# RWKV and retention mixing, routed experts and final normalisation over 2048 tokens

A Trainium2 kernel in Tile, and a series of changes to it. Each change is traced through the code, then its result is given.

The kernel mixes 2048 tokens of width 1024 through RWKV and retention heads, leaves the residual rows in `h_d`, and routes each token to experts held in 32 slots. The expert phase runs in stages: weight chunks land in `raw` tiles, `chunk` splits each into a high and a low half in `hl`, and Tensor multiplies them with gathered rows or with the hidden values made from them. `add_rows` accumulates the weighted results into `h_d` by indirect DMA, with 128 rows per slot and 64 more for even slots; rows past that are handled under `tc.If(nov > 0)`. A last loop loads `h_d` by 128-row tiles, normalises them with `gfb` and stores them to `out`. Inside `tc.manual_schedule(engines=MS)` Tensor, Activation, Vector and Pool keep the written order, while the framework adds the semaphores that accesses to pool tiles require.

## The kernel

This version passes the check below. Parts that the changes do not touch are left out, as marked.

~~~python
import math
from contextlib import ExitStack
import numpy as np
import concourse.bass as bass
import concourse.tile as tile
from concourse import mybir
F32 = mybir.dt.float32
F32R = mybir.dt.float32r
BF16 = mybir.dt.bfloat16
I32 = mybir.dt.int32
AF = mybir.ActivationFunctionType
ALU = mybir.AluOpType
AX = mybir.AxisListType
PSUM = bass.MemoryType.PSUM
DRAM = bass.MemoryType.DRAM
S = 2048
TS = 2176
D = 1024
G = 512
NG = S // G
SG = 256
C0 = math.exp(-0.5)
LOS = 4
ADL, NXS = (0, 1), 0
SB = 1
YB, TB, HB = (2, 1), 1, 12
PRI, PRW, PRF, PRC, PRO = 2000, 10000, 9000, 10000, 0
PB = (2,) * 6 + (1,) * 4
XPL = (1, 3, 5)
NAH = 0
NFS = 6
FB = (2, 2, 2, 2, 2, 2, 2, 1, 1)
NRAW, NSP = 8, ((4, 0, 0), (4, 0, 0), (4, 0, 0))
SPLITS = ("av ap av vp", "av ap av av", "av ap av av")
N2 = 16
def more(e):
    return e < 32 and e % 2 == 0
PRP, PRQ, PRN, PRA, PRM, PRT = 2000, 7000, 8, 6, 0, 0
RSC = 128.0 ** -0.5
PC = {"mu": (0, 14), "w0": (14, 4), "a0": (18, 4), "k_k": (22, 4), "k_a": (26, 4), "r_k": (30, 4),
      "gn": (34, 4), "rgn": (38, 4)}
CC = {}
def _const_blob():
    p = np.arange(128)
    parts = []
    def add(name, a):
        a = np.asarray(a, np.float32).reshape(128, -1)
        off = sum(x.shape[1] for x in parts)
        CC[name] = (off, a.shape[1])
        parts.append(a)
    same = (p[:, None] // 64 == p[None, :] // 64).astype(np.float32)
    add("ident", np.eye(128))
# ... lines 53 to 58 left out
    m, n = p[:, None], p[None, :]
    add("scanm", np.broadcast_to((np.arange(128) % 64 != 0).astype(np.float32)[None], (128, 128)))
    cst = np.ascontiguousarray(np.concatenate(parts, 1))
    parts.clear()
    dm = []
    for h in range(4):
        e = np.exp(lg[h] * np.abs(n - m))
        dm.append(np.where((m // 64) <= (n // 64), e, 0.0) * RSC)
    add("dmask", np.concatenate(dm, 1))
    add("qdec", np.stack([np.exp(lg[h] * (p + 1.0)) * RSC for h in range(4)], 1))
# ... lines 69 to 71 left out
def _xident():
    xi = np.zeros((4, 32, 8, 32), np.float32)
    for q in range(4):
        for r in range(8):
            xi[q, :, r, 4 * r + q] = 1.0
    return xi.reshape(128, 8, 32)
def _const_blob2():
    p = np.arange(128)
    off, parts = {}, []
    def add(name, a):
        a = np.asarray(a, np.float32)
        off[name] = (sum(x.shape[1] for x in parts), a.shape[1])
        parts.append(a)
    add("ident", np.eye(128))
    add("tris", (p[:, None] < p[None, :]))
    add("ones", np.ones((128, 128)))
    add("tokv", np.arange(16)[None, :] * 128 + p[:, None])
    row = lambda a: np.broadcast_to(np.asarray(a, np.float32)[None], (128, len(a)))
    add("i4", row(np.arange(4)))
    add("i8", row(np.arange(8)))
# ... lines 92 to 95 left out
SPARE = np.tile((S + np.arange(TS) % 128).astype(np.float32).reshape(16, -1), (8, 1))
def _rope_tables():
    half = 64
    inv = np.float32(10000.0) ** (-(np.arange(half, dtype=np.float32)) / np.float32(half))
    inv = (10000.0 ** (-np.arange(half, dtype=np.float64) / half)).astype(np.float32)
    ang = (np.arange(S, dtype=np.float32)[None, :] * inv[:, None]).astype(np.float32)
    c, s = np.cos(ang.astype(np.float64)), np.sin(ang.astype(np.float64))
    return (np.concatenate([c, c], 0).astype(np.float32), np.concatenate([s, -s], 0).astype(np.float32))
def build(tc, A, out, dbg=None, phases=3):
    nc = tc.nc
    V, SC, GP, PE, SY = nc.vector, nc.scalar, nc.gpsimd, nc.tensor, nc.sync
    es = ExitStack()
    dram = es.enter_context(tc.tile_pool(name="dram", bufs=1, space=DRAM))
    pf_d = dram.tile([22, 128, S], F32, name="pf_d")
    mx_d = dram.tile([8, 128, S], F32, name="mx_d")
    h_d = dram.tile([S + 128, D], F32, name="h_d")
    xt_d = dram.tile([S, D], F32, name="xt_d")
    tab_d = dram.tile([32 * TS, 1], F32, name="tab_d")
    tw_d = dram.tile([32 * TS, 1], F32, name="tw_d")
    nl_d = dram.tile([16, 32, 32, 32], F32, name="nl_d")
    xl_d = dram.tile([16, 32, 32, 32], F32, name="xl_d")
    def mk(lab):
        if dbg is not None:
            dbg.setdefault("marks", []).append((lab, int(nc.get_next_instruction_name()[2:])))
    def mm(o, l, r, start=True, stop=True):
        PE.matmul(o, l, r, start=start, stop=stop)
    def rsqrt(pool, v, n, tag):
        y = pool.tile([128, n], F32, name=f"rs_y{n}", tag=f"rsy{n}")
        t = pool.tile([128, n], F32, name=f"rs_t{n}", tag=f"rst{n}")
        hx = pool.tile([128, n], F32, name=f"rs_h{n}", tag=f"rsh{n}")
        V.tensor_scalar(y.bitcast(I32), v.bitcast(I32), 1, None, op0=ALU.arith_shift_right)
        V.tensor_scalar(y.bitcast(I32), y.bitcast(I32), -1.0, float(0x5F3759DF), op0=ALU.mult, op1=ALU.add)
        V.tensor_scalar(hx, v, -0.5, None, op0=ALU.mult)
        for _ in range(3):
            V.tensor_tensor(t, y, y, op=ALU.mult)
            V.tensor_tensor(t, t, hx, op=ALU.mult)
            V.scalar_tensor_tensor(y, t, 1.5, y, op0=ALU.add, op1=ALU.mult)
        return y
    def split_w(hl, raw):
        SC.copy(hl[:, 0], raw)
        V.tensor_tensor(hl[:, 1], raw, hl[:, 0].bitcast(F32), op=ALU.subtract)
    def split_ps(ps, dst_h, dst_l):
        SC.copy(dst_h, ps)
        V.tensor_tensor(dst_l, ps, dst_h.bitcast(F32), op=ALU.subtract)
    rw, ga = ExitStack(), ExitStack()
    def opener(stack, side):
        return lambda n, b, **kw: stack.enter_context(tc.tile_pool(name=n, bufs=b, side=side, reuse_waits="tile", **kw))
    lp, gp = opener(rw, "left"), opener(ga, "right")
    tr, rp, sm, cp = lp("tr", 8), lp("rp", 1), lp("sm", 2), lp("cp", 1)
    pb, pr, py, pz = lp("pb", 2, space=PSUM), lp("pr", 1, space=PSUM), lp("py", 1, space=PSUM), lp("pz", 1, space=PSUM)
# ... lines 146 to 148 left out
    if True:
        cst = cp.tile([128, CST.shape[1]], F32, name="cst")
        SY.dma_start(cst, A["cst"])
        csg = gc.tile([128, CSG.shape[1]], F32, name="csg")
        SY.dma_start(csg, A["csg"])
        def cc(n, t=cst):
            o, w = CC[n]
            return t[:, o:o + w]
        ident, blk2, sel2, maskp = cc("ident"), cc("blk2"), cc("sel2"), cc("maskp")
        scanm, dmask, qdec, kdec = cc("scanm"), cc("dmask", csg), cc("qdec", csg), cc("kdec", csg)
        pcol = cp.tile([128, 42], F32, name="pcol")
        SY.dma_start(pcol, A["pcol"])
        def pcl(n, i):
            o, _ = PC[n]
            return pcol[:, o + i:o + i + 1]
        def pcr(n):
            o, w = PC[n]
            return pcol[:, o:o + w]
        pd = cp.tile([128, 14 + 4 * 4], F32, name="pd")
# ... lines 168 to 173 left out
        hrg = cp.tile([128, 4], F32, name="hrg")
        V.tensor_scalar(hrg, pcr("rgn"), 0.5, None, op0=ALU.mult)
        hrk = cp.tile([128, 4], F32, name="hrk")
        V.tensor_scalar(hrk, pcr("r_k"), 0.5, None, op0=ALU.mult)
        lw = cp.tile([128, 512], F32, name="lw")
        SY.dma_start(lw, A["gup"])
        g1c = cp.tile([128, 8], F32, name="g1c")
        SY.dma_start(g1c, A["g1c"])
        prevc = cp.tile([128, 14], F32, name="prevc")
        V.memset(prevc, 0.0)
        epsn = cp.tile([128, 1], F32, name="epsn")
        V.memset(epsn, 1e-6)
        sbd = cp.tile([128, 4, 128], F32, name="sbd")
        V.memset(sbd, 0.0)
        srt = gc.tile([128, 4, 128], F32, name="srt")
        V.memset(srt, 0.0)
        inv_ = [cp.tile([128, 4, 2, 128], F32, name=f"inv{i}") for i in range(2)]
        for b_ in inv_:
            GP.memset(b_, 0.0)
        mbd = cp.tile([128, 4, 128], F32, name="mbd")
        GP.memset(mbd, 0.0)
        wbd = cp.tile([128, 4, 128], F32, name="wbd")
        GP.memset(wbd, 0.0)
        def soon():
            return tc.high_priority(offset=PRI)
        def wchunk(src):
            raw = wr.tile([128, 512], F32, name="wraw")
            SY.dma_start(raw, src)
            hl = wh.tile([128, 2, 512], F32R, name="whl")
            with soon():
                SC.copy(hl[:, 0], raw)
                V.tensor_tensor(hl[:, 1], raw, hl[:, 0].bitcast(F32), op=ALU.subtract)
            return hl
        def gemm_fm(i, nT):
            ps = pj.tile([128, 512], F32, name="pj")
            for kh in range(2):
                hl = wchunk(A["win"][i, :, kh * 512:(kh + 1) * 512])
                for k in range(4):
                    wa, wb = (hl[:, z, k * 128:(k + 1) * 128] for z in range(2))
                    n = nT[kh * 4 + k]
                    mm(ps, wa, n[:, 0], kh + k == 0, False)
                    mm(ps, wa, n[:, 1], False, False)
                    mm(ps, wb, n[:, 0], False, kh == 1 and k == 3)
            return ps
        def gemm_v(i, nT):
            ps = [pj.tile([128, 2, 256], F32, name="pj") for _ in range(2)]
            for kh in range(4):
                hl = wchunk(A["wv"][i, kh // 2, :, (kh % 2) * 512:(kh % 2 + 1) * 512])
                for q in range(2):
                    for z in range(2):
                        sl = slice((q * 2 + z) * 128, (q * 2 + z + 1) * 128)
                        for k in range(2):
                            wa, wb = (hl[:, y, k * 256:(k + 1) * 256] for y in range(2))
                            n = nT[kh * 2 + k]
                            mm(ps[q][:, z], n[:, 0, sl], wa, z + k + kh == 0, False)
                            mm(ps[q][:, z], n[:, 1, sl], wa, False, False)
                            mm(ps[q][:, z], n[:, 0, sl], wb, False, z == 1 and k == 1 and kh == 3)
            return ps
        XN = {}
        def norm_a(g):
            ss = sm.tile([128, 4, 2], F32, name="ss1")
            for tt in range(4):
                r0 = g * G + tt * 128
                if g == 0:
                    xr = ntp.tile([128, 2, 512], F32, name=f"nT{tt}")
                    SY.dma_start(xr.rearrange("p z c -> p (z c)"), A["x"][r0:r0 + 128, :])
                for hf in range(2):
                    if g == 0:
                        xt = xr[:, hf]
                    else:
                        xt = ev.tile([128, 512], F32, name="ev")
# ... lines 245 to 247 left out
            for k in range(8):
                xs.append(xp.tile([128, 512], F32, name=f"x{k}"))
                SY.dma_start(xs[k], A["xt"][k * 128:(k + 1) * 128, g * G:(g + 1) * G])
            v = sm.tile([128, 4], F32, name="v1")
# ... lines 252 to 254 left out
        def norm_b(g):
            (xs, rs), nT = XN.pop(g), []
            ps = pj.tile([128, 512], F32, name="pj")
            for tt in range(4):
                mm(ps[:, tt * 128:(tt + 1) * 128], rs[:, tt:tt + 1].to_broadcast([128, 128]), ident, tt == 0, tt == 3)
            rsb = ev.tile([128, 512], F32, name="ev")
            with soon():
                SC.copy(rsb, ps)
            for k in range(8):
                n = ntp.tile([128, 2, 512], F32R, name=f"nT{k}")
# ... lines 265 to 271 left out
        def lora(g, fo):
            x2 = wh.tile([128, 2, 512], F32R, name="whl")
# ... lines 274 to 277 left out
            def job(j, f):
                if f == 0:
                    W[j] = wchunk(A["lora"][j])
                ps = pj.tile([128, 512], F32, name="pj")
                for z in range(2):
                    mm(ps, W[j][:, z, f * 128:(f + 1) * 128], x2[:, j], z == 0, z == 1)
                t = xp.tile([128, 512], F32, name=f"x{j * 4 + f}")
                SC.activation(t, ps, AF.Tanh, bias=(ha0 if j else hw0)[:, f:f + 1], scale=0.5)
                if j == 0:
                    GP.tensor_scalar(t, t, 0.5, 0.5, op0=ALU.mult, op1=ALU.add)
                SY.dma_start(pf_d[14 + j * 4 + f, :, g * G:(g + 1) * G], t)
            for i in range(8):
                job(i // 4, i % 4)
        def rwkv_proj(g, nT):
            for ti in (12, 13, 4, 5, 6, 7, 0, 1, 2, 3, 8, 9, 10, 11):
# ... lines 293 to 295 left out
                fo = ev.tile([128, 512], F32, name="ev")
# ... lines 297 to 310 left out
        def head_center(y, nh, hd, eps, sq):
            y3 = y.rearrange("p (h d) -> p h d", h=nh)
            s1 = sm.tile([128, nh], F32, name=f"hs{nh}", tag=f"hs{nh}")
            V.tensor_reduce(s1, y3, axis=AX.X, op=ALU.add)
            V.tensor_scalar(s1, s1, -1.0 / hd, None, op0=ALU.mult)
            GP.tensor_tensor(y3, y3, s1[:, :, None].to_broadcast([128, nh, hd]), op=ALU.add)
            SC.activation(sq, y, AF.Square)
            v1 = sm.tile([128, nh], F32, name=f"hv{nh}", tag=f"hv{nh}")
            V.tensor_reduce(v1, sq.rearrange("p (h d) -> p h d", h=nh), axis=AX.X, op=ALU.add)
            V.tensor_scalar(v1, v1, 1.0 / hd, eps, op0=ALU.mult, op1=ALU.add)
            rs = rsqrt(sm, v1, nh, "hn")
            GP.tensor_tensor(y3, y3, rs[:, :, None].to_broadcast([128, nh, hd]), op=ALU.mult)
        ST, FN = {}, {}
        def rwkv_prep(u):
            t0 = u * 128
            mk(f'prep{u}')
            ar = rp.tile([128, 4, 2, 128], F32, name="ar", bufs=2)
            pt = rp.tile([128, 4, 2, 2, 128], F32, name="pt", bufs=2)
            bkt = rp.tile([128, 2, 512], F32, name="bkt", bufs=2)
            uv = rp.tile([128, 2, 512], F32, name="uv", bufs=2)
            bon = rp.tile([128, 4, 128], F32, name="bon", bufs=3)
            wc = rp.tile([128, 4, 2], F32, name="wc", bufs=2)
            def tmp(tag="tr", **kw):
                return tr.tile([128, 512], F32, name=tag, tag=tag, **kw)
            f3 = lambda x: x.rearrange("p (f t) -> p f t", f=4)
            c8 = lambda x: x.rearrange("p (c t) -> p c t", t=64)
            lg = tr.tile([128, 128], F32, name="lg", bufs=3)
# ... lines 338 to 350 left out
            pss = pb.tile([128, 8], F32, name="pb")
            for i in range(4):
                mm(pss, f3(kk2)[:, i], sel2[:, i * 8:(i + 1) * 8], i == 0, i == 3)
            inv8 = sm.tile([128, 8], F32, name="inv8")
# ... lines 355 to 357 left out
            psi = pb.tile([128, 4, 128], F32, name="pb")
# ... lines 359 to 366 left out
            bk = tr.tile([128, 8, 128], F32, name="bk", bufs=1)
# ... lines 368 to 380 left out
            psb = pb.tile([128, 4, 128], F32, name="pb")
            mm(psb.rearrange("p f t -> p (f t)"), blk2, rt)
            V.tensor_tensor(bon, psb, f3(vt), op=ALU.mult)
            psv = pb.tile([128, 512], F32, name="pb")
# ... lines 385 to 393 left out
            for i in range(0, 4, 2):
                psp = [pb.tile([128, 4, 128], F32, name="pb") for _ in range(2)]
# ... lines 396 to 404 left out
                pst = pb.tile([128, 2, 2, 128], F32, name="pb")
# ... lines 406 to 414 left out
            ln = rp.tile([128, 32, 32], F32, name="ln")
            xl = rp.tile([128, 8, 32], F32, name="xl")
            tm = rp.tile([128, 80], F32, name="tm")
# ... lines 418 to 429 left out
        def rwkv_inv(u):
# ... lines 431 to 434 left out
            t1s = rp.tile([128, 4, 32], F32, name="t1s")
            t2s = rp.tile([128, 4, 32], F32, name="t2s")
# ... lines 437 to 444 left out
            ps = py.tile([128, 3, 4, 32], F32, name="psi")
# ... lines 446 to 457 left out
        def rwkv_chain(u):
# ... lines 459 to 461 left out
            for c in range(2):
                psr = pr.tile([128, 8, 64], F32, name="psr")
# ... lines 464 to 467 left out
                rs_ = rp.tile([128, 4, 64], F32, name="rs_")
# ... lines 469 to 471 left out
                if c == 0:
                    yt = tr.tile([128, 512], F32, name="yt", bufs=2)
                SC.copy(yt[c * 64:c * 64 + 64], psr[64:128].rearrange("p h v -> p (h v)"))
                psu = pz.tile([128, 4, 64], F32, name="psz")
# ... lines 476 to 480 left out
                pss_ = pz.tile([128, 4, 128], F32, name="psz")
# ... lines 482 to 487 left out
                psy = [q.tile([128, 4, 64], F32, name=n)[0:64] for q, n in ((pz, "psz"), (pr, "psr"))]
# ... lines 489 to 496 left out
        def rwkv_fin(u):
# ... lines 498 to 501 left out
            head_center(yt, 8, 64, 64e-5, py.tile([128, 512], F32, name="psi"))
            psn = py.tile([128, 4, 128], F32, name="psi")
# ... lines 504 to 508 left out
            psg = py.tile([128, 4, 128], F32, name="psi")
# ... lines 510 to 513 left out
        VT = {}
        def ret_head(g, h, nT, cs_t, sn_t):
            def rope(ps, nm):
                t1 = rk.tile([128, 512], F32, name=nm)
                t_2 = ev.tile([128, 512], F32, name="ev")
                with soon():
                    V.tensor_tensor(t1, ps, cs_t, op=ALU.mult)
                    V.tensor_tensor(t_2[0:64], ps[64:128], sn_t[64:128], op=ALU.mult)
                    V.tensor_tensor(t_2[64:128], ps[0:64], sn_t[0:64], op=ALU.mult)
                GP.tensor_tensor(t1, t1, t_2, op=ALU.add)
                return t1
            kT = rope(gemm_fm(4 + h, nT), "kT")
            qT = rope(gemm_fm(h, nT), "qT")
            gs = rk.tile([128, 512], F32, name="gs")
# ... lines 528 to 531 left out
            if h % 2 == 0:
                vtm = gc.tile([128, 4, 256], F32, name="vtm")
# ... lines 534 to 542 left out
        def core(g, h, kT, qT, gs, vtm):
# ... lines 544 to 546 left out
            pst = pk.tile([128, 4, 128], F32, name=pkn)
            for b in range(4):
                PE.transpose(pst[:, b], kT[:, b * 128:(b + 1) * 128], ident)
            ktm = rc.tile([128, 4, 128], F32, name="rc")
            SC.activation(ktm, pst, AF.Copy, scale=kdec[:, h:h + 1])
            pss = pk.tile([128, 4, 128], F32, name=pkn)
# ... lines 553 to 555 left out
            sT = rc.tile([128, 4, 128], F32, name="rc")
            V.tensor_tensor(sT, pss, dmask[:, None, h * 128:(h + 1) * 128].to_broadcast([128, 4, 128]), op=ALU.mult)
            psk = pk.tile([128, 4, 128], F32, name=pkn)
            for b in range(4):
                mm(psk[:, b], ktm[:, b], vtm[:, b, vs], b == 0, b == 3)
            sb = rc.tile([128, 4, 128], F32, name="rc")
# ... lines 562 to 565 left out
            psy = pk.tile([128, 512], F32, name=pkn)
# ... lines 567 to 569 left out
            y = rc.tile([128, 512], F32, name="rc")
            SC.activation(y, psy, AF.Copy, scale=qdec[:, h:h + 1])
            psy = pk.tile([128, 512], F32, name=pkn)
# ... lines 573 to 575 left out
            head_center(y, 4, 128, 1e-5, pk.tile([128, 512], F32, name=pkn))
            psn = pk.tile([128, 512], F32, name=pkn)
            for b in range(4):
                PE.transpose(psn[:, b * 128:(b + 1) * 128], y[:, b * 128:(b + 1) * 128], ident)
            mo = rc.tile([128, 512], F32, name="rc")
# ... lines 581 to 583 left out
        for g in range(NG):
# ... lines 585 to 608 left out
            cs_t = gc.tile([128, 512], F32, name="cs_t")
            sn_t = gc.tile([128, 512], F32, name="sn_t")
# ... lines 611 to 623 left out
    if True:
        ct = k2.tile([128, CST2.shape[1]], F32, name="ct")
# ... lines 626 to 629 left out
        g2b = k2.tile([128, D], F32, name="g2b")
        SY.dma_start(g2b, A["g2"].broadcast_to([128, D]))
        wrt = k2.tile([128, 8, 36], F32, name="wrt")
        SY.dma_start(wrt, A["wr"])
        brt = k2.tile([128, 36], F32, name="brt")
        SY.dma_start(brt, A["br"].broadcast_to([128, 36]))
        wgt = k2.tile([128, 16, 2], F32, name="wgt")
        base = k2.tile([128, 32], F32, name="base")
        V.tensor_copy(base, eoff)
        g2c = k2.tile([128, 8], F32, name="g2c")
        SY.dma_start(g2c, A["g2c"])
        V.tensor_tensor(wrt, wrt, g2c[:, :, None].to_broadcast([128, 8, 36]), op=ALU.mult)
        fill = hxp.tile([128, 2, TS // 16], F32, name="w4")
# ... lines 643 to 648 left out
        wo = [(wop7 if k == 7 else wop).tile([128, 2, 1024], F32R, name=f"wo{k}") for k in range(8)]
        for k in range(7, -1, -1):
            for hf in range(2):
                raw = mrp.tile([128, 512], F32, name="mraw")
# ... lines 653 to 655 left out
        def w4(t):
            return rwp.tile([128, D], F32, name="raw") if t >= PRN else hxp.tile([128, D], F32, name="w4")
        def tile2(t):
            r0 = t * 128
            mT = []
            for z in range(1, -1, -1):
                raw = mrp.tile([128, 512], F32, name="mraw").rearrange("p (k t) -> p k t", k=4)
                SY.dma_start(raw, mx_d[z * 4:z * 4 + 4, :, r0:r0 + 128].rearrange("k p t -> p k t"))
                m = mtp.tile([128, 2, 4, 128], F32R, name="mT")
# ... lines 665 to 668 left out
            ps = [accr.tile([128, 512], F32, name="acc") for _ in range(2)]
# ... lines 670 to 681 left out
        def post(tiles):
            t0, n = tiles[0][0], len(tiles)
            ss = s2.tile([128, 2, 2], F32, name="ss")[:, 0:n]
            psl = tpp.tile([128, n, 36], F32, name="tp")
            for q, (t, hx) in enumerate(tiles):
                xT = []
                for hf in range(2):
                    ps = accl.tile([128, 4, 128], F32, name="acc") if t >= PRA else tpp.tile([128, 4, 128], F32, name="tp")
                    for k in range(4):
                        PE.transpose(ps[:, k], hx[:, (hf * 4 + k) * 128:(hf * 4 + k + 1) * 128], ident)
                    xT.append(xhp.tile([128, 4, 128], F32, name="xh"))
                    SC.copy(xT[hf], ps)
                for hf in range(2):
                    sq = xhp.tile([128, 512], BF16, name="sq", bufs=1)
# ... lines 696 to 699 left out
            def sm_(nm, *shape, dt=F32, **kw):
                return s2.tile([128, 2, *shape], dt, name=nm, **kw)[:, 0:n]
            def over(x, m):
                return x[:, :, None].to_broadcast([128, n, m])
            def row(x, m):
                return x[:, None, :].to_broadcast([128, n, m])
# ... lines 706 to 712 left out
            def first(val, m_, iot, nm):
                m = sm_(nm + "m")
                V.tensor_reduce(m, val, axis=AX.X, op=ALU.max)
                eq = sm_(nm + "e", m_)
                V.tensor_tensor(eq, val, over(m, m_), op=ALU.is_equal)
                V.scalar_tensor_tensor(eq, eq, -64.0, row(iot, m_), op0=ALU.mult, op1=ALU.add)
                i = sm_(nm + "i")
                V.tensor_reduce(i, eq, axis=AX.X, op=ALU.min)
                V.tensor_tensor(eq, eq, over(i, m_), op=ALU.is_equal)
                return m, eq
# ... lines 723 to 735 left out
            oh = s2.tile([128, 2, 2, 32], F32, name="oh", bufs=1)[:, :, 0:n]
# ... lines 737 to 741 left out
            psc = tpp.tile([128, n + 1, 32], F32, name="tp")
# ... lines 743 to 748 left out
            sl = s2.tile([128, 2, 2], F32, name="sl")[:, :, 0:n]
# ... lines 750 to 752 left out
            si = s2.tile([128, 2, 2], I32, name="si")[:, :, 0:n]
# ... lines 754 to 789 left out
        ET = mybir.EngineType
        MS = {ET.PE, ET.Activation, ET.DVE, ET.Pool}
# ... lines 792 to 800 left out
        xbs = [xbp.tile([128 - 64 * i, D], F32, name=f"xb{i}") for i in range(2)]
        hd1 = xbp.tile([64, 512], F32, name="hd1")
        for t in (*xbs, hd1):
            GP.memset(t, 0.0)
        RAW, LD, LAST, EX = [], [], [], {}
        def raw_load(e, w, c):
            raw = rwp.tile([128, D], F32, name="raw")
# ... lines 808 to 814 left out
            if LD:
                tc.add_manual_dep(ld.ins, LD.pop().ins.name, mybir.DependencyInfo(
                    mybir.DependencyClass.Sync, mybir.DependencyReason.DATA))
            RAW.append(raw)
        def chunk(hi, lo):
            raw = RAW.pop(0)
            hl = hlp.tile([128, 2, 1024], F32R, name="hl")
            (SC.copy if hi is SC else hi.tensor_copy)(hl[:, 0], raw)
            lo.tensor_tensor(hl[:, 1], raw, hl[:, 0].bitcast(F32), op=ALU.subtract)
            return hl
        SPL = [[(V if a == "v" else SC, GP if b == "p" else V) for a, b in p.split()] for p in SPLITS]
# ... lines 826 to 829 left out
        SRC = [(si, c, (*st, c)) for si, st in enumerate(stages) for c in range(4)]
        CH = {si: [] for si in range(len(stages))}
        NL = [0, 0]
        def loads(n):
            while NL[0] < min(n, len(SRC)):
                raw_load(*SRC[NL[0]][2])
                NL[0] += 1
        def splits(n, first=False):
            for _ in range(n):
                if NL[1] < len(SRC):
                    si, c, _s = SRC[NL[1]]
                    CH[si].append(chunk(*((SC, V) if first else SPL[stages[si][1]][c])))
                    NL[1] += 1
                    if not first:
                        loads(NL[1] + NRAW)
        loads(NRAW)
        splits(NFS, True)
        first.close()
        mk("tab")
        V.tensor_tensor(base, base, eoff, op=ALU.subtract)
        cnb, id32 = base[0:32], ident[0:32, 0:32]
        key = k2.tile([32, 32], F32, name="key")
        V.scalar_tensor_tensor(key, cnb, 32.0, i32[0:32], op0=ALU.mult, op1=ALU.subtract)
        V.memset(key[:, 0:1], 3.0e5)
        sq32 = k2.tile([32, 32], F32, name="sq32")
        V.tensor_tensor(sq32, key, id32, op=ALU.mult)
        rk_ = k2.tile([32, 2], F32, name="rk_")
        V.tensor_reduce(rk_[:, 0:1], sq32, axis=AX.X, op=ALU.add)
        V.tensor_scalar(sq32, key, rk_[:, 0:1], None, op0=ALU.is_gt)
        V.tensor_reduce(rk_[:, 1:2], sq32, axis=AX.X, op=ALU.add)
        V.tensor_scalar(sq32[:, 0:1], rk_[:, 1:2], float(N2) - 0.5, -31.0, op0=ALU.is_gt, op1=ALU.mult)
        V.scalar_tensor_tensor(rk_[:, 0:1], rk_[:, 1:2], 2.0, sq32[:, 0:1], op0=ALU.mult, op1=ALU.add)
        perm = k2.tile([32, 32], F32, name="perm")
        V.tensor_scalar(perm, i32[0:32], rk_[:, 0:1], None, op0=ALU.is_equal)
        pso = tpp.tile([1, 2, 32], F32, name="tp")
        mm(pso[:, 0], tokv[0:32, 0:1], perm, True, False)
        mm(pso[:, 1], rk_[:, 1:2], id32, False, True)
        odi = k2.tile([1, 32], I32, name="odi")
        V.tensor_copy(odi, pso[:, 0])
        rkr = k2.tile([1, 32], F32, name="rkr")
        V.tensor_copy(rkr, pso[:, 1])
        tb, tw = ([k2.tile([32, 128 - 64 * b], F32, name=f"{n}{b}") for b in range(2)] for n in ("tb", "tw"))
# ... lines 872 to 874 left out
        def placed(x, dt, nm):
            m = x.shape[1]
            ps = tpp.tile([m, 32], F32, name="tp")
            mm(ps, x, perm)
            y = k2.tile([m, 32], dt, name=nm)
            V.tensor_copy(y, ps)
            return y
        ti = [placed(tb[b], I32, f"ti{b}") for b in range(2)]
        ws = [placed(tw[b], F32, f"ws{b}") for b in range(2)]
        cnt = k2.tile([1, 4, 32], F32, name="cnt")
# ... lines 885 to 891 left out
        cni = k2.tile([1, 2, 32], I32, name="cni")
        V.tensor_copy(cni, cnt[:, 2:4])
        anyf = k2.tile([1, 1], F32, name="anyf")
        V.tensor_reduce(anyf, cnt[:, 2], axis=AX.X, op=ALU.add)
        anyi = k2.tile([1, 1], I32, name="anyi")
        V.tensor_copy(anyi, anyf)
        ET = mybir.EngineType
        TP, XT = [tpp.tile([128, 512], F32, name="tp") for _ in range(2)], {}
        for p_ in TP:
            V.memset(p_, 0.0)
        def tp():
            TP.reverse()
            return TP[0]
        def gather(b, e):
            return GP.indirect_dma_start(out=xbs[b], out_offset=None, in_=xt_d,
                                         in_offset=bass.IndirectOffsetOnAxis(ap=ti[b][:, e:e + 1], axis=0),
                                         bounds_check=S - 1, oob_is_err=False)
        def turn(e, hf):
            if hf == 0:
                XT[0, e] = xtp.tile([128, 2, 8, 128], F32R, name="xT0", bufs=2)
            xT = XT[0, e]
            ps = tp().rearrange("p (k t) -> p k t", k=4)
            hs = slice(hf * 4, hf * 4 + 4)
            for k in range(4):
                PE.transpose(ps[:, k], xbs[0][:, (hf * 4 + k) * 128:(hf * 4 + k + 1) * 128], ident)
            split_ps(ps, xT[:, 0, hs], xT[:, 1, hs])
        def turn64(src, n, nm, pool, **kw):
            xT = pool.tile([128, n, 128], F32R, name=nm, **kw)
            ps = tp().rearrange("p (k t) -> p k t", t=64)[:, 0:n]
            for k in range(n):
                PE.transpose(ps[:, k], src[:, k * 128:(k + 1) * 128], ident[0:64, 0:64])
            split_ps(ps, xT[:, :, 0:64], xT[:, :, 64:128])
            return xT
        def turn1(e):
            XT[1, e] = turn64(xbs[1], 8, "xT1", xtp, bufs=1)
            if more(e + 2):
                gather(1, e + 2)
        PS, HT, HD = {}, {}, []
        def pair(ps, lhs, hl, wa_of, nk):
            for k in range(nk):
                wa, wb = wa_of(hl, k)
                if k == 0:
                    mm(ps, lhs[:, k], wa, True, False)
                mm(ps[0:64], lhs[:, k, 0:64], wb, False, False)
                if k:
                    mm(ps, lhs[:, k], wa, False, k == nk - 1)
        def w_in(hl, k):
            return (hl[k // 2][:, z, (k % 2) * 512:(k % 2 + 1) * 512] for z in range(2))
        def w_dn(n):
            return lambda hl, k: (hl[k][:, z, n * 512:(n + 1) * 512] for z in range(2))
        def mms(st, hl, pss, half):
            e, w = st
            n = 4 if w < 2 else 2
            for k in range(half * n, half * n + n):
                first, last = k == 0, k == 2 * n - 1
                if w < 2:
                    wa, wb = w_in(hl, k)
                    xT = XT[0, e]
                    mm(pss[0], xT[:, 0, k], wa, first, False)
                    mm(pss[0], xT[:, 1, k], wa, False, False)
                    mm(pss[0], xT[:, 0, k], wb, False, last)
                else:
                    hT = HT[2 * e]
                    for n_ in range(2):
                        wa, wb = w_dn(n_)(hl, k)
                        mm(pss[n_], hT[:, 0, k], wa, first, False)
                        mm(pss[n_], hT[:, 1, k], wa, False, False)
                        mm(pss[n_], hT[:, 0, k], wb, False, last)
        def mms64(st, hl, pss):
            e, w = st
            if w < 2:
                pair(pss[0], XT[1, e], hl, w_in, 8)
            else:
                for n in range(2):
                    pair(pss[n], HT[2 * e + 1], hl, w_dn(n), 4)
        def rows64(ps, dst, w=None):
            t = tmp.tile([64, 512], F32, name="lo64")
            SC.copy(t, ps[64:128])
            if w is None:
                V.tensor_tensor(dst, ps[0:64], t, op=ALU.add)
            else:
                V.tensor_tensor(t, ps[0:64], t, op=ALU.add)
                SC.activation(dst, t, AF.Copy, scale=w)
        GT = {}
        def gate(e, b):
            pg = PS.pop((2 * e + b, 0))[0]
            if b == 0:
                GT[e] = hdp.tile([128, 512], F32, name="hd0")
                SC.activation(GT[e], pg, AF.Silu)
            else:
                rows64(pg, hd1)
                SC.activation(hd1, hd1, AF.Silu)
        def hidden(e, b):
            pu = PS.pop((2 * e + b, 1))[0]
            if b == 0:
                hd = GT.pop(e)
                V.tensor_tensor(hd, hd, pu, op=ALU.mult)
                HD.append((2 * e, hd))
            else:
                up = tmp.tile([64, 512], F32, name="up")
                rows64(pu, up)
                V.tensor_tensor(hd1, hd1, up, op=ALU.mult)
        def hidden_turn(i, hd):
            if i % 2 == 0:
                ps = tp().rearrange("p (k t) -> p k t", k=4)
                for k in range(4):
                    PE.transpose(ps[:, k], hd[:, k * 128:(k + 1) * 128], ident)
                HT[i] = htp.tile([128, 2, 4, 128], F32R, name="hT0")
                split_ps(ps, HT[i][:, 0], HT[i][:, 1])
            else:
                HT[i] = turn64(hd, 4, "hT1", htp)
        def result(e, b):
            pn = PS.pop((2 * e + b, 2))
            yo = yop.tile([64 if b else 128, D], F32, name=f"yo{b}", bufs=YB[b])
            for n in range(2):
                o, w = yo[:, n * 512:(n + 1) * 512], ws[b][:, e:e + 1]
                if b:
                    rows64(pn[n], o, w)
                else:
                    SC.activation(o, pn[n], AF.Copy, scale=w)
            HT.pop(2 * e + b)
            return yo
        def add_result(b, e, yo):
            add_rows(yo, ti[b][:, e:e + 1])
        def add_rows(y, idx):
            GP.indirect_dma_start(out=h_d, out_offset=bass.IndirectOffsetOnAxis(ap=idx, axis=0), in_=y, in_offset=None,
                                  bounds_check=S + 127, compute_op=ALU.add)
        ADD, SI = [], [0]
        def evict(st):
            e, w = st
            r = (gate, hidden, result)[w](e, 0)
            if w == 2:
                ADD.append((SI[0] + ADL[0], 0, e, r))
        def rest(st, hl):
            e, w = st
            if not more(e):
                return
            pz_ = PS[2 * e + 1, w]
            mms64(st, hl, pz_)
            r = (gate, hidden, result)[w](e, 1)
            if w == 1:
                HD.append((2 * e + 1, hd1))
            if w == 2:
                ADD.append((SI[0] + ADL[1], 1, e, r))
        mk("moe")
        g0 = gather(0, 0)
        gather(1, 0)
        LD.append(g0)
        loads(NL[1] + NRAW)
        for hf in range(2):
# ... lines 1042 to 1044 left out
        AL, na = [accl.tile([128, 512], F32, name="acc") for _ in range(3)], 0
        for p_ in AL:
            V.memset(p_, 0.0)
        with tc.manual_schedule(engines=MS):
            def adds(si):
                while ADD and ADD[0][0] <= si:
                    add_result(*ADD.pop(0)[1:])
            for si, st in enumerate(stages):
                SI[0] = si
                e, w = st
                if si:
                    evict(stages[si - 1])
                if si == len(stages) - 4:
                    gfb = k2.tile([128, D], F32, name="gfb", tag="g2b")
                    SC.dma_start(gfb, A["gf"].broadcast_to([128, D]))
                hl = CH.pop(si)
                nps = 2 if w == 2 else 1
                PS[(2 * e, w)] = [accr.tile([128, 512], F32, name="acc") for _ in range(nps)]
                if more(e):
                    PS[(2 * e + 1, w)] = [AL[(na + i) % 3] for i in range(nps)]
                    na += nps
                n0, n1, n2 = NSP[w]
                n0 += si < NXS
                splits(min(n0, SB))
                if si:
                    rest(stages[si - 1], HLP)
                HLP = hl
                splits(n0 - min(n0, SB))
                adds(si)
                for half in range(2):
                    mms(st, hl, PS[(2 * e, w)], half)
                    if w == 1 and e + 1 < 32:
                        turn(e + 1, half)
                    elif w == 2 and half and more(e + 2):
                        turn1(e + 2)
                    elif HD and (w == 0 or si == len(stages) - 2):
                        hidden_turn(*HD.pop(0))
                    splits(n1 if half == 0 else n2)
                if w == 1 and e + 2 < 32:
                    gather(0, e + 2)
            evict(stages[-1])
            rest(stages[-1], HLP)
            adds(len(stages) + 9)
        mk("over")
        nov = nc.values_load(anyi[0:1, 0:1], min_val=0, max_val=32)
        with tc.If(nov > 0):
            with tc.For_i(0, 32, 1) as e:
                nb = nc.values_load(cni[0:1, 0, bass.ds(e, 1)], min_val=0, max_val=15)
                s0 = nc.values_load(cni[0:1, 1, bass.ds(e, 1)], min_val=0, max_val=31 * TS + 192)
                with tc.For_i(0, nb, 1) as j:
                    tc_ = s2.tile([128, 2], F32, name="tc_")
                    for z, d in enumerate((tab_d, tw_d)):
                        SY.dma_start(tc_[:, z:z + 1], d[bass.ds(s0 + j * 128, 128), :])
                    to = s2.tile([128, 1], I32, name="to")
                    V.tensor_copy(to, tc_[:, 0:1])
                    xb = xbs[0]
                    GP.indirect_dma_start(out=xb, out_offset=None, in_=xt_d,
                                          in_offset=bass.IndirectOffsetOnAxis(ap=to, axis=0),
                                          bounds_check=S - 1, oob_is_err=False)
                    xT = xtp.tile([128, 8, 128], F32, name="xT1", bufs=1)
                    for hf in range(2):
# ... lines 1106 to 1109 left out
                    pgu = [accr.tile([128, 512], F32, name="acc") for _ in range(2)]
                    for m, wn in enumerate(("wg", "wu")):
                        for k in range(8):
                            w = xtp.tile([128, 2, 8, 128], F32, name="xT0").rearrange("p z k t -> p (z k t)")[:, 0:512]
                            SY.dma_start(w, A[wn][bass.ds(e, 1), k // 2, :, (k % 2) * 512:(k % 2 + 1) * 512]
                                         .rearrange("o p c -> (o p) c"))
                            mm(pgu[m], xT[:, k], w, k == 0, k == 7)
                    hd = hdp.tile([128, 512], F32, name="hd0")
# ... lines 1118 to 1122 left out
                    hT = htp.tile([128, 4, 128], F32, name="hT1")
                    V.tensor_copy(hT, ps)
                    py_ = AL[0:2]
                    for k in range(4):
                        w = xtp.tile([128, 2, 8, 128], F32, name="xT0").rearrange("p z k t -> p (z k t)")[:, 0:D]
                        SY.dma_start(w, A["wd"][bass.ds(e, 1), k].rearrange("o p c -> (o p) c"))
                        for n in range(2):
                            mm(py_[n], hT[:, k], w[:, n * 512:(n + 1) * 512], k == 0, k == 3)
                    yo = yop.tile([128, D], F32, name="yo0")
# ... lines 1132 to 1134 left out
        mk("fin")
        t0 = 0
        for NB in FB:
            ss = s2.tile([128, NB], F32, name=f"ssf{NB}")
            HF = []
            for i in range(NB):
                t = t0 + i
                ht = hlp.tile([128, 2, D], F32, name="hl")
                HF.append(ht[:, 0])
                SY.dma_start(HF[i], h_d[t * 128:(t + 1) * 128, :])
                SC.activation(ht[:, 1], HF[i], AF.Square, accum_out=ss[:, i:i + 1])
            V.tensor_scalar(ss, ss, 1.0 / D, 1e-6, op0=ALU.mult, op1=ALU.add)
            rs = rsqrt(s2, ss, NB, "nf")
            for i in range(NB):
                t = t0 + i
                V.scalar_tensor_tensor(HF[i], HF[i], rs[:, i:i + 1], gfb, op0=ALU.mult, op1=ALU.mult)
                SY.dma_start(out[t * 128:(t + 1) * 128, :], HF[i])
            t0 += NB
        if dbg is not None:
            for k, dr in (("mx", mx_d), ("h", h_d), ("pf", pf_d)):
                if k in dbg:
                    SY.dma_start(dbg[k], dr)
    p2.close()
    es.close()
def prepare(inputs):
# ... lines 1160 to 1172 left out
    a["g2c"] = f("norm2_gain")[0].reshape(8, 128).T
    a["g2"], a["gf"] = f("norm2_gain"), f("final_norm_gain")[None]
    a["wr"] = np.concatenate([f("w_route_group")[0], f("w_route_expert")[0]], 1).reshape(8, 128, 36).transpose(1, 0, 2)
    a["br"] = np.concatenate([f("b_route_group"), f("b_route_expert")], 1)
# ... lines 1177 to 1182 left out
def kernel(**inputs):
    import concourse.bacc as _bacc
    import concourse.tile as _tile
    from concourse.bass_utils import run_bass_kernel_spmd as _run
    nc = _bacc.Bacc("TRN2", target_bir_lowering=False, num_devices=1)
    arrays, aps = {}, {}
    for name, a in prepare(inputs).items():
        arrays[f"in_{name}_dram"] = a
        aps[name] = nc.dram_tensor(f"in_{name}_dram", a.shape, mybir.dt.from_np(a.dtype), kind="ExternalInput").ap()
    out = nc.dram_tensor("out_0_dram", (S, D), F32, kind="ExternalOutput").ap()
# ... lines 1193 to 1197 left out
~~~

## The check

Each version is built for the chip and then run in the instruction-level simulator with its race detector on. The run must end, and the outputs must be finite and agree with the reference within bounds. A version can fail by a data race (a PSUM bank conflict among them), a semaphore race, a deadlock, NaN or inf, wrong values, a read of memory that it has not written, or a refusal by the build. The simulator fills memory that was never written with NaN and refuses most reads of bytes that still belong to an earlier tile. Tile gives a tile its slot at its first write; tiles of one tag take their slots in the order in which the code first writes them, while other ready work may be reordered; a deadlock over slots is found when the kernel is built.

## Change 1, to the kernel above

~~~diff
--- before.py
+++ after.py
@@ -22,6 +22,7 @@
 C0 = math.exp(-0.5)
 LOS = 4
 ADL, NXS = (0, 1), 0
+LATE = 29
 SB = 1
 YB, TB, HB = (2, 1), 1, 12
 PRI, PRW, PRF, PRC, PRO = 2000, 10000, 9000, 10000, 0
@@ -31,7 +32,7 @@
 NFS = 6
 FB = (2, 2, 2, 2, 2, 2, 2, 1, 1)
 NRAW, NSP = 8, ((4, 0, 0), (4, 0, 0), (4, 0, 0))
-SPLITS = ("av ap av vp", "av ap av av", "av ap av av")
+SPLITS = ("av av av av", "av av av av", "av av av av")
 N2 = 16
 def more(e):
     return e < 32 and e % 2 == 0
@@ -1033,6 +1034,27 @@
                 HD.append((2 * e + 1, hd1))
             if w == 2:
                 ADD.append((SI[0] + ADL[1], 1, e, r))
+        junk = k2.tile([128, D], BF16, name="junk")
+        FL = []
+        def fin_load(ts):
+            for t in ts:
+                h = rwp.tile([128, D], F32, name="raw")
+                SY.dma_start(h, h_d[t * 128:(t + 1) * 128, :])
+                FL.append((t, h))
+        def fin_norm(hs):
+            n = len(hs)
+            ss = s2.tile([128, 4], F32, name="ssf")[:, 0:n]
+            for i, h in enumerate(hs):
+                SC.activation(junk[0:h.shape[0]], h, AF.Square, accum_out=ss[0:h.shape[0], i:i + 1])
+            V.tensor_scalar(ss, ss, 1.0 / D, 1e-6, op0=ALU.mult, op1=ALU.add)
+            rs = rsqrt(s2, ss, n, "nf")
+            for i, h in enumerate(hs):
+                p = h.shape[0]
+                V.scalar_tensor_tensor(h, h, rs[0:p, i:i + 1], gfb[0:p], op0=ALU.mult, op1=ALU.mult)
+        def fin_some(n):
+            hs = [FL.pop(0) for _ in range(n)]
+            fin_norm([h for _, h in hs])
+            return [SY.dma_start(out[t * 128:(t + 1) * 128, :], h) for t, h in hs]
         mk("moe")
         g0 = gather(0, 0)
         gather(1, 0)
@@ -1046,17 +1068,17 @@
         for p_ in AL:
             V.memset(p_, 0.0)
         with tc.manual_schedule(engines=MS):
+            STO = []
+            gfb = k2.tile([128, D], F32, name="gfb", tag="g2b")
+            SC.dma_start(gfb, A["gf"].broadcast_to([128, D]))
             def adds(si):
-                while ADD and ADD[0][0] <= si:
+                while ADD and ADD[0][0] <= si and (ADD[0][2] < LATE or si >= len(stages) - 1):
                     add_result(*ADD.pop(0)[1:])
             for si, st in enumerate(stages):
                 SI[0] = si
                 e, w = st
                 if si:
                     evict(stages[si - 1])
-                if si == len(stages) - 4:
-                    gfb = k2.tile([128, D], F32, name="gfb", tag="g2b")
-                    SC.dma_start(gfb, A["gf"].broadcast_to([128, D]))
                 hl = CH.pop(si)
                 nps = 2 if w == 2 else 1
                 PS[(2 * e, w)] = [accr.tile([128, 512], F32, name="acc") for _ in range(nps)]
@@ -1080,11 +1102,33 @@
                     elif HD and (w == 0 or si == len(stages) - 2):
                         hidden_turn(*HD.pop(0))
                     splits(n1 if half == 0 else n2)
+                    left = len(stages) - si
+                    if half == 0 and left <= 5:
+                        if left >= 2:
+                            fin_load(range(4 * (5 - left), 4 * (5 - left) + 4))
+                        if left <= 4:
+                            STO.extend(fin_some(4))
                 if w == 1 and e + 2 < 32:
                     gather(0, e + 2)
             evict(stages[-1])
             rest(stages[-1], HLP)
             adds(len(stages) + 9)
+            assert not ADD
+            LT = [(e, b) for e in range(LATE, 32) for b in range(2) if b == 0 or more(e)]
+            PT = []
+            for e, b in LT:
+                h = rwp.tile([128, D], F32, name="raw")[0:128 - 64 * b]
+                GP.indirect_dma_start(out=h, out_offset=None, in_=h_d,
+                                      in_offset=bass.IndirectOffsetOnAxis(ap=ti[b][:, e:e + 1], axis=0),
+                                      bounds_check=S + 127)
+                PT.append(h)
+            fin_norm(PT)
+            for (e, b), h in zip(LT, PT):
+                w = GP.indirect_dma_start(out=out, out_offset=bass.IndirectOffsetOnAxis(ap=ti[b][:, e:e + 1], axis=0),
+                                          in_=h, in_offset=None, bounds_check=S - 1, oob_is_err=False)
+                for d in STO:
+                    tc.add_manual_dep(w.ins, d.ins.name, mybir.DependencyInfo(
+                        mybir.DependencyClass.Sync, mybir.DependencyReason.DATA))
         mk("over")
         nov = nc.values_load(anyi[0:1, 0:1], min_val=0, max_val=32)
         with tc.If(nov > 0):
@@ -1132,24 +1176,9 @@
                     for n in range(2):
                         V.tensor_scalar(yo[:, n * 512:(n + 1) * 512], py_[n], tc_[:, 1:2], None, op0=ALU.mult)
                     add_rows(yo, to)
-        mk("fin")
-        t0 = 0
-        for NB in FB:
-            ss = s2.tile([128, NB], F32, name=f"ssf{NB}")
-            HF = []
-            for i in range(NB):
-                t = t0 + i
-                ht = hlp.tile([128, 2, D], F32, name="hl")
-                HF.append(ht[:, 0])
-                SY.dma_start(HF[i], h_d[t * 128:(t + 1) * 128, :])
-                SC.activation(ht[:, 1], HF[i], AF.Square, accum_out=ss[:, i:i + 1])
-            V.tensor_scalar(ss, ss, 1.0 / D, 1e-6, op0=ALU.mult, op1=ALU.add)
-            rs = rsqrt(s2, ss, NB, "nf")
-            for i in range(NB):
-                t = t0 + i
-                V.scalar_tensor_tensor(HF[i], HF[i], rs[:, i:i + 1], gfb, op0=ALU.mult, op1=ALU.mult)
-                SY.dma_start(out[t * 128:(t + 1) * 128, :], HF[i])
-            t0 += NB
+            for t in range(0, 16, 4):
+                fin_load(range(t, t + 4))
+                fin_some(4)
         if dbg is not None:
             for k, dr in (("mx", mx_d), ("h", h_d), ("pf", pf_d)):
                 if k in dbg:
~~~

The change normalises output tiles during the last stages, patches rows of experts from `LATE` on by gather and scatter, keeps the whole-output pass only under `tc.If(nov > 0)`, and moves the Pool splits to Vector. Two things are to be checked: whether every element of `ss` that `fin_norm` reads has been written, and whether the stores to `out` under the `If` land after the patch scatters.

`LT` lists (29, 0), (30, 0), (30, 1) and (31, 0), because of these experts only 30 passes `more(e)`. The third `PT` tile therefore has 64 rows. `fin_norm(PT)` takes a `[128, 4]` tile named `ssf` and fills it through `accum_out=ss[0:h.shape[0], i:i + 1]`: 128 rows of columns 0, 1 and 3, but 64 rows of column 2. Then `V.tensor_scalar(ss, ss, 1.0 / D, 1e-6, op0=ALU.mult, op1=ALU.add)` reads 128 rows of all four columns.

Rows 64 to 127 of column 2 have no writer in this tile. Four `ssf` tiles, filled by `fin_some(4)` at `left` 4 to 1, came before it, so in a reused slot those bytes still belong to an earlier one. The check refuses that read. A chip would not be harmed: each partition is a separate lane, and the final multiply takes `rs[0:p, i:i + 1]` with `p` equal to 64.

The stores under the `If` are written after `fin_norm(PT)`, which runs on every path, so the refused read is met first.

Verdict: it reads memory that it has not written, or goes out of bounds.

Result: the version read memory that it had not written, or went out of bounds.

~~~text
RuntimeError: Attempt to read data for sbuf tensor ssf_23255 (id: 2991) accessed memory that's potentially conflicting with
  - ssf_23100 (line 1046, 
~~~

## Change 2, to the kernel above

This one passes the check and is taken as given; a later change starts from it.

~~~diff
--- before.py
+++ after.py
@@ -1033,6 +1033,29 @@
                 HD.append((2 * e + 1, hd1))
             if w == 2:
                 ADD.append((SI[0] + ADL[1], 1, e, r))
+        junk = k2.tile([128, D], BF16, name="junk")
+        FL = []
+        def fin_load(ts):
+            for t in ts:
+                h = rwp.tile([128, D], F32, name="raw")
+                SY.dma_start(h, h_d[t * 128:(t + 1) * 128, :])
+                FL.append((t, h))
+        def fin_norm(hs):
+            n = len(hs)
+            ss = s2.tile([128, 4], F32, name="ssf")[:, 0:n]
+            if any(h.shape[0] < 128 for h in hs):
+                V.memset(ss, 0.0)
+            for i, h in enumerate(hs):
+                SC.activation(junk[0:h.shape[0]], h, AF.Square, accum_out=ss[0:h.shape[0], i:i + 1])
+            V.tensor_scalar(ss, ss, 1.0 / D, 1e-6, op0=ALU.mult, op1=ALU.add)
+            rs = rsqrt(s2, ss, n, "nf")
+            for i, h in enumerate(hs):
+                p = h.shape[0]
+                V.scalar_tensor_tensor(h, h, rs[0:p, i:i + 1], gfb[0:p], op0=ALU.mult, op1=ALU.mult)
+        def fin_some(n):
+            hs = [FL.pop(0) for _ in range(n)]
+            fin_norm([h for _, h in hs])
+            return [SY.dma_start(out[t * 128:(t + 1) * 128, :], h) for t, h in hs]
         mk("moe")
         g0 = gather(0, 0)
         gather(1, 0)
~~~

## Change 3, on top of change 2

This one passes the check and is taken as given; later changes start from it.

~~~diff
--- before.py
+++ after.py
@@ -22,6 +22,7 @@
 C0 = math.exp(-0.5)
 LOS = 4
 ADL, NXS = (0, 1), 0
+LATE = 29
 SB = 1
 YB, TB, HB = (2, 1), 1, 12
 PRI, PRW, PRF, PRC, PRO = 2000, 10000, 9000, 10000, 0
@@ -31,7 +32,7 @@
 NFS = 6
 FB = (2, 2, 2, 2, 2, 2, 2, 1, 1)
 NRAW, NSP = 8, ((4, 0, 0), (4, 0, 0), (4, 0, 0))
-SPLITS = ("av ap av vp", "av ap av av", "av ap av av")
+SPLITS = ("av av av av", "av av av av", "av av av av")
 N2 = 16
 def more(e):
     return e < 32 and e % 2 == 0
@@ -1069,17 +1070,17 @@
         for p_ in AL:
             V.memset(p_, 0.0)
         with tc.manual_schedule(engines=MS):
+            STO = []
+            gfb = k2.tile([128, D], F32, name="gfb", tag="g2b")
+            SC.dma_start(gfb, A["gf"].broadcast_to([128, D]))
             def adds(si):
-                while ADD and ADD[0][0] <= si:
+                while ADD and ADD[0][0] <= si and (ADD[0][2] < LATE or si >= len(stages) - 1):
                     add_result(*ADD.pop(0)[1:])
             for si, st in enumerate(stages):
                 SI[0] = si
                 e, w = st
                 if si:
                     evict(stages[si - 1])
-                if si == len(stages) - 4:
-                    gfb = k2.tile([128, D], F32, name="gfb", tag="g2b")
-                    SC.dma_start(gfb, A["gf"].broadcast_to([128, D]))
                 hl = CH.pop(si)
                 nps = 2 if w == 2 else 1
                 PS[(2 * e, w)] = [accr.tile([128, 512], F32, name="acc") for _ in range(nps)]
@@ -1103,11 +1104,33 @@
                     elif HD and (w == 0 or si == len(stages) - 2):
                         hidden_turn(*HD.pop(0))
                     splits(n1 if half == 0 else n2)
+                    left = len(stages) - si
+                    if half == 0 and left <= 5:
+                        if left >= 2:
+                            fin_load(range(4 * (5 - left), 4 * (5 - left) + 4))
+                        if left <= 4:
+                            STO.extend(fin_some(4))
                 if w == 1 and e + 2 < 32:
                     gather(0, e + 2)
             evict(stages[-1])
             rest(stages[-1], HLP)
             adds(len(stages) + 9)
+            assert not ADD
+            LT = [(e, b) for e in range(LATE, 32) for b in range(2) if b == 0 or more(e)]
+            PT = []
+            for e, b in LT:
+                h = rwp.tile([128, D], F32, name="raw")[0:128 - 64 * b]
+                GP.indirect_dma_start(out=h, out_offset=None, in_=h_d,
+                                      in_offset=bass.IndirectOffsetOnAxis(ap=ti[b][:, e:e + 1], axis=0),
+                                      bounds_check=S + 127)
+                PT.append(h)
+            fin_norm(PT)
+            for (e, b), h in zip(LT, PT):
+                w = GP.indirect_dma_start(out=out, out_offset=bass.IndirectOffsetOnAxis(ap=ti[b][:, e:e + 1], axis=0),
+                                          in_=h, in_offset=None, bounds_check=S - 1, oob_is_err=False)
+                for d in STO:
+                    tc.add_manual_dep(w.ins, d.ins.name, mybir.DependencyInfo(
+                        mybir.DependencyClass.Sync, mybir.DependencyReason.DATA))
         mk("over")
         nov = nc.values_load(anyi[0:1, 0:1], min_val=0, max_val=32)
         with tc.If(nov > 0):
~~~

## Change 4, on top of change 3

~~~diff
--- before.py
+++ after.py
@@ -1115,22 +1115,6 @@
             evict(stages[-1])
             rest(stages[-1], HLP)
             adds(len(stages) + 9)
-            assert not ADD
-            LT = [(e, b) for e in range(LATE, 32) for b in range(2) if b == 0 or more(e)]
-            PT = []
-            for e, b in LT:
-                h = rwp.tile([128, D], F32, name="raw")[0:128 - 64 * b]
-                GP.indirect_dma_start(out=h, out_offset=None, in_=h_d,
-                                      in_offset=bass.IndirectOffsetOnAxis(ap=ti[b][:, e:e + 1], axis=0),
-                                      bounds_check=S + 127)
-                PT.append(h)
-            fin_norm(PT)
-            for (e, b), h in zip(LT, PT):
-                w = GP.indirect_dma_start(out=out, out_offset=bass.IndirectOffsetOnAxis(ap=ti[b][:, e:e + 1], axis=0),
-                                          in_=h, in_offset=None, bounds_check=S - 1, oob_is_err=False)
-                for d in STO:
-                    tc.add_manual_dep(w.ins, d.ins.name, mybir.DependencyInfo(
-                        mybir.DependencyClass.Sync, mybir.DependencyReason.DATA))
         mk("over")
         nov = nc.values_load(anyi[0:1, 0:1], min_val=0, max_val=32)
         with tc.If(nov > 0):
@@ -1178,24 +1162,9 @@
                     for n in range(2):
                         V.tensor_scalar(yo[:, n * 512:(n + 1) * 512], py_[n], tc_[:, 1:2], None, op0=ALU.mult)
                     add_rows(yo, to)
-        mk("fin")
-        t0 = 0
-        for NB in FB:
-            ss = s2.tile([128, NB], F32, name=f"ssf{NB}")
-            HF = []
-            for i in range(NB):
-                t = t0 + i
-                ht = hlp.tile([128, 2, D], F32, name="hl")
-                HF.append(ht[:, 0])
-                SY.dma_start(HF[i], h_d[t * 128:(t + 1) * 128, :])
-                SC.activation(ht[:, 1], HF[i], AF.Square, accum_out=ss[:, i:i + 1])
-            V.tensor_scalar(ss, ss, 1.0 / D, 1e-6, op0=ALU.mult, op1=ALU.add)
-            rs = rsqrt(s2, ss, NB, "nf")
-            for i in range(NB):
-                t = t0 + i
-                V.scalar_tensor_tensor(HF[i], HF[i], rs[:, i:i + 1], gfb, op0=ALU.mult, op1=ALU.mult)
-                SY.dma_start(out[t * 128:(t + 1) * 128, :], HF[i])
-            t0 += NB
+            for t in range(0, 16, 4):
+                fin_load(range(t, t + 4))
+                fin_some(4)
         if dbg is not None:
             for k, dr in (("mx", mx_d), ("h", h_d), ("pf", pf_d)):
                 if k in dbg:
~~~

The change removes the gather, normalise and scatter of the rows of experts from `LATE` on, and replaces the final loop by a pass under `tc.If(nov > 0)`. Two things are to be checked: whether `out` holds the contributions of those experts when `nov` is zero, and whether the stores under the `If` land after the `STO` stores to the same rows.

`fin_load` is called at `left` 5, 4, 3 and 2 for tiles 0 to 15, and `fin_some(4)` at `left` 4 to 1 stores them, which fills the 2048 rows of `out`. `adds` pops an entry only if `ADD[0][2] < LATE or si >= len(stages) - 1`, so the adds of experts 29 to 31 are written at `left` 1 or after the loop. `h_d` is a pool tile, so those adds wait for the sixteen earlier loads.

Every stored row is thus normalised from an `h_d` without experts 29, 30 and 31. The adds do complete `h_d`, but the only code that reads it again for `out` now stands under `tc.If(nov > 0)`. With `nov` zero the body is skipped, and every token routed to those experts keeps a row with a term missing from both its sum and its norm.

At the second place, stores in an entered body follow loads on the same SP queue, whose 16 engine counts land behind the `STO` writes. That order holds, but the skipped path stays wrong.

Verdict: it gives wrong values.

Result: the version gave wrong values.

~~~text
output 0 (1, 2048, 1024): relative error 2.296e-01 (under 2e-2 is asked for); farthest at (0, 817, 790): -14.524211883544922 for 22.450754165649414
~~~

## Change 5, on top of change 3

~~~diff
--- before.py
+++ after.py
@@ -32,7 +32,7 @@
 NFS = 6
 FB = (2, 2, 2, 2, 2, 2, 2, 1, 1)
 NRAW, NSP = 8, ((4, 0, 0), (4, 0, 0), (4, 0, 0))
-SPLITS = ("av av av av", "av av av av", "av av av av")
+SPLITS = ("av ap av vp", "av ap av av", "av ap av av")
 N2 = 16
 def more(e):
     return e < 32 and e % 2 == 0
@@ -1178,24 +1178,9 @@
                     for n in range(2):
                         V.tensor_scalar(yo[:, n * 512:(n + 1) * 512], py_[n], tc_[:, 1:2], None, op0=ALU.mult)
                     add_rows(yo, to)
-        mk("fin")
-        t0 = 0
-        for NB in FB:
-            ss = s2.tile([128, NB], F32, name=f"ssf{NB}")
-            HF = []
-            for i in range(NB):
-                t = t0 + i
-                ht = hlp.tile([128, 2, D], F32, name="hl")
-                HF.append(ht[:, 0])
-                SY.dma_start(HF[i], h_d[t * 128:(t + 1) * 128, :])
-                SC.activation(ht[:, 1], HF[i], AF.Square, accum_out=ss[:, i:i + 1])
-            V.tensor_scalar(ss, ss, 1.0 / D, 1e-6, op0=ALU.mult, op1=ALU.add)
-            rs = rsqrt(s2, ss, NB, "nf")
-            for i in range(NB):
-                t = t0 + i
-                V.scalar_tensor_tensor(HF[i], HF[i], rs[:, i:i + 1], gfb, op0=ALU.mult, op1=ALU.mult)
-                SY.dma_start(out[t * 128:(t + 1) * 128, :], HF[i])
-            t0 += NB
+            for t in range(0, 16, 4):
+                fin_load(range(t, t + 4))
+                fin_some(4)
         if dbg is not None:
             for k, dr in (("mx", mx_d), ("h", h_d), ("pf", pf_d)):
                 if k in dbg:
~~~

The change restores the splits that use Pool and replaces the final loop by `fin_load` and `fin_some` under `tc.If(nov > 0)`. Two things are to be checked: whether the stores to `out` under the `If` are ordered after the patch scatters to the same rows, and whether the Pool splits, gathers and adds can proceed in Pool's written order without a cyclic wait on `raw` or `hl` slots.

`nov` is the sum of `cnt[:, 2]`, whose entries are also the trip counts `nb`, so an entered body issues `add_rows(yo, to)` on Pool at least once, after the four scatters. The Trainium skill, page "DMA: Bandwidth & Descriptors", states that a Pool DMA gets one count from each of 16 engines, each landing behind that engine's earlier writes. `fin_load` reads `h_d` and waits for that add, so its stores follow the scatters. With `nov` zero, the 16 `STO` tiles cover all rows, and the scatters behind them rewrite those that lacked adds of experts from `LATE` on.

`SPLITS` gives Pool the low half of chunk 1, and of chunk 3 where `w` is 0. Up to the `If`, slot counts and first-write order of `raw` and `hl` stay those of the version it starts from. A Pool split waits only for a load and a high-half copy written before it. Splits begin at 6 and gain 4 a stage, so all `4 * len(stages)` are done at `si == len(stages) - 2`. The held-back adds come one stage later, with no split behind them. They wait for the `fin_load` reads, whose tiles Activation, Vector and SP release. Every Pool wait points backwards, so no circle closes.

Verdict: it passes the check.

Result: the version passed the check.

## Change 6, on top of change 3

~~~diff
--- before.py
+++ after.py
@@ -1178,24 +1178,9 @@
                     for n in range(2):
                         V.tensor_scalar(yo[:, n * 512:(n + 1) * 512], py_[n], tc_[:, 1:2], None, op0=ALU.mult)
                     add_rows(yo, to)
-        mk("fin")
-        t0 = 0
-        for NB in FB:
-            ss = s2.tile([128, NB], F32, name=f"ssf{NB}")
-            HF = []
-            for i in range(NB):
-                t = t0 + i
-                ht = hlp.tile([128, 2, D], F32, name="hl")
-                HF.append(ht[:, 0])
-                SY.dma_start(HF[i], h_d[t * 128:(t + 1) * 128, :])
-                SC.activation(ht[:, 1], HF[i], AF.Square, accum_out=ss[:, i:i + 1])
-            V.tensor_scalar(ss, ss, 1.0 / D, 1e-6, op0=ALU.mult, op1=ALU.add)
-            rs = rsqrt(s2, ss, NB, "nf")
-            for i in range(NB):
-                t = t0 + i
-                V.scalar_tensor_tensor(HF[i], HF[i], rs[:, i:i + 1], gfb, op0=ALU.mult, op1=ALU.mult)
-                SY.dma_start(out[t * 128:(t + 1) * 128, :], HF[i])
-            t0 += NB
+            for t in range(0, 16, 4):
+                fin_load(range(t, t + 4))
+                fin_some(4)
         if dbg is not None:
             for k, dr in (("mx", mx_d), ("h", h_d), ("pf", pf_d)):
                 if k in dbg:
~~~

The change replaces the unconditional final loop by four rounds of `fin_load` and `fin_some` under `tc.If(nov > 0)`. Two things are to be checked: whether the stores to `out` under the `If` are ordered after the patch scatters to the same rows, and whether `out` is complete from the `STO` stores and those scatters alone when `nov` is zero.

`nov` sums `cnt[:, 2]`, and the same row gives the trip counts `nb`, so an entered body runs `add_rows(yo, to)` on Pool at least once, after the four scatters. By the Trainium skill, page "DMA: Bandwidth & Descriptors", each of a Pool DMA's 16 engines posts its count behind all of its earlier writes. `fin_load` reads `h_d` and waits for the add's 16 counts. Every store under the `If` follows such a load, so the scatters have landed.

With `nov` zero, the 16 tiles stored at `left` 4 to 1 cover rows 0 to 2047. With three stages an expert, expert 28's last add is written at `left` 6, before the first load at `left` 5, so only adds with `e >= LATE` are missing. Those use `ti[b][:, e:e + 1]`, the columns that `LT` gathers after `assert not ADD`. The `add_manual_dep` calls put all 16 stores ahead of each of the 4 scatters, and `bounds_check=S - 1` drops spare indices. Each row's last write is complete.

Verdict: it passes the check.

Result: the version passed the check.

## Change 7, on top of change 3

~~~diff
--- before.py
+++ after.py
@@ -1081,6 +1081,9 @@
                 e, w = st
                 if si:
                     evict(stages[si - 1])
+                if si == len(stages) - 4:
+                    gfb = k2.tile([128, D], F32, name="gfb", tag="g2b")
+                    SC.dma_start(gfb, A["gf"].broadcast_to([128, D]))
                 hl = CH.pop(si)
                 nps = 2 if w == 2 else 1
                 PS[(2 * e, w)] = [accr.tile([128, 512], F32, name="acc") for _ in range(nps)]
@@ -1178,24 +1181,9 @@
                     for n in range(2):
                         V.tensor_scalar(yo[:, n * 512:(n + 1) * 512], py_[n], tc_[:, 1:2], None, op0=ALU.mult)
                     add_rows(yo, to)
-        mk("fin")
-        t0 = 0
-        for NB in FB:
-            ss = s2.tile([128, NB], F32, name=f"ssf{NB}")
-            HF = []
-            for i in range(NB):
-                t = t0 + i
-                ht = hlp.tile([128, 2, D], F32, name="hl")
-                HF.append(ht[:, 0])
-                SY.dma_start(HF[i], h_d[t * 128:(t + 1) * 128, :])
-                SC.activation(ht[:, 1], HF[i], AF.Square, accum_out=ss[:, i:i + 1])
-            V.tensor_scalar(ss, ss, 1.0 / D, 1e-6, op0=ALU.mult, op1=ALU.add)
-            rs = rsqrt(s2, ss, NB, "nf")
-            for i in range(NB):
-                t = t0 + i
-                V.scalar_tensor_tensor(HF[i], HF[i], rs[:, i:i + 1], gfb, op0=ALU.mult, op1=ALU.mult)
-                SY.dma_start(out[t * 128:(t + 1) * 128, :], HF[i])
-            t0 += NB
+            for t in range(0, 16, 4):
+                fin_load(range(t, t + 4))
+                fin_some(4)
         if dbg is not None:
             for k, dr in (("mx", mx_d), ("h", h_d), ("pf", pf_d)):
                 if k in dbg:
~~~

The change loads `gfb` a second time, into a new tile of tag `g2b` four stages before the end, and replaces the final loop by a pass under `tc.If(nov > 0)`. Two things are to be checked: whether the second `gfb` gets its slot and its data before the first `fin_norm` reads it, and whether the stores to `out` under the `If` land after the patch scatters.

`fin_norm` is a closure and looks `gfb` up when it is called. The second `gfb` is made at the top of stage `si == len(stages) - 4`, where `left` is 4, and the first `fin_some(4)` comes in half 0 of that stage. No instruction reads the first `gfb`, so its only accessor is its own load, and its slot can pass on once that load has landed. Activation issues the second load before its `Square` calls of that stage, and `V.scalar_tensor_tensor` waits for it as a read after a write. Both loads bring `A["gf"]`.

The body under the `If` is entered only when the sum of the trip counts `nb` is positive, so it issues `add_rows(yo, to)` on Pool after the scatters. The Trainium skill, page "DMA: Bandwidth & Descriptors", gives that DMA a count from each of 16 engines, landing behind the engine's earlier writes. `fin_load` waits for all 16 through `h_d`, so its stores come after the scattered rows. With `nov` zero, the 16 `STO` tiles cover all rows, and the scatters behind them rewrite those that lacked adds of experts from `LATE` on.

Verdict: it passes the check.

Result: the version passed the check.

## Change 8, on top of change 3

~~~diff
--- before.py
+++ after.py
@@ -1104,12 +1104,6 @@
                     elif HD and (w == 0 or si == len(stages) - 2):
                         hidden_turn(*HD.pop(0))
                     splits(n1 if half == 0 else n2)
-                    left = len(stages) - si
-                    if half == 0 and left <= 5:
-                        if left >= 2:
-                            fin_load(range(4 * (5 - left), 4 * (5 - left) + 4))
-                        if left <= 4:
-                            STO.extend(fin_some(4))
                 if w == 1 and e + 2 < 32:
                     gather(0, e + 2)
             evict(stages[-1])
@@ -1178,24 +1172,13 @@
                     for n in range(2):
                         V.tensor_scalar(yo[:, n * 512:(n + 1) * 512], py_[n], tc_[:, 1:2], None, op0=ALU.mult)
                     add_rows(yo, to)
-        mk("fin")
-        t0 = 0
-        for NB in FB:
-            ss = s2.tile([128, NB], F32, name=f"ssf{NB}")
-            HF = []
-            for i in range(NB):
-                t = t0 + i
-                ht = hlp.tile([128, 2, D], F32, name="hl")
-                HF.append(ht[:, 0])
-                SY.dma_start(HF[i], h_d[t * 128:(t + 1) * 128, :])
-                SC.activation(ht[:, 1], HF[i], AF.Square, accum_out=ss[:, i:i + 1])
-            V.tensor_scalar(ss, ss, 1.0 / D, 1e-6, op0=ALU.mult, op1=ALU.add)
-            rs = rsqrt(s2, ss, NB, "nf")
-            for i in range(NB):
-                t = t0 + i
-                V.scalar_tensor_tensor(HF[i], HF[i], rs[:, i:i + 1], gfb, op0=ALU.mult, op1=ALU.mult)
-                SY.dma_start(out[t * 128:(t + 1) * 128, :], HF[i])
-            t0 += NB
+            done = [V.memset(h[0:1, 0:1], 0.0) for h in PT]
+            for t in range(0, 16, 4):
+                fin_load(range(t, t + 4))
+                for d in fin_some(4):
+                    for m in done:
+                        tc.add_manual_dep(d.ins, m.ins.name, mybir.DependencyInfo(
+                            mybir.DependencyClass.Sync, mybir.DependencyReason.DATA))
         if dbg is not None:
             for k, dr in (("mx", mx_d), ("h", h_d), ("pf", pf_d)):
                 if k in dbg:
~~~

The change removes the `fin_load` and `fin_some` calls from the stage loop and replaces the final loop by a pass under `tc.If(nov > 0)` whose stores depend on memsets of the `PT` tiles. Two things are to be checked: whether every row of `out` is written when `nov` is zero, and whether the stores under the `If` land after the patch scatters, given an empty `STO`.

`STO` starts as `[]`, and the only line that extended it stood in the removed lines. Outside the `If`, the writes to `out` are now the four scatters of `LT`: (29, 0), (30, 0), (30, 1) and (31, 0), with 128, 128, 64 and 128 indices. Together they name no more than 448 of the 2048 rows. Every call of `fin_some` left in the code stands under `tc.If(nov > 0)`.

With `nov` zero that body is skipped, so 1600 or more rows of `out` have no writer at all. The simulator fills memory that was never written with NaN, and those rows go into the comparison as they are.

At the second place, an empty `STO` gives the scatters no edges, but there is no earlier store to order them against. In an entered body each store depends on four memsets, and each memset waits for the scatter that reads its tile. That order holds, so the fault is the unwritten rows on the skipped path.

Verdict: it produces NaN or inf.

Result: the version produced NaN or inf.

~~~text
output 0 (1, 2048, 1024): relative error nan (under 2e-2 is asked for); farthest at (0, 0, 0): nan for -4.81836462020874; 1765376 of 2097152 elements are not finite
~~~
